# Layer-0 input projection: the z-gate epilogue moved onto its own background lane

A Trainium2 kernel in Tile, reviewed for correctness before it was run.

## The reference

~~~python
import math
import jax
import jax.numpy as jnp
from jax import lax
import numpy as np
D_MODEL = 2048
BATCH = 1
SEQ = 512
DEPTH = 2
N_A_LAYERS = DEPTH // 2
N_B_LAYERS = DEPTH - N_A_LAYERS
SSM_WIDTH = D_MODEL // 2
SSM_GROUP = 16
SSM_GROUPS = SSM_WIDTH // SSM_GROUP
SSM_STATE = 64
DT_MIN = 0.001
DT_MAX = 0.1
N_HEADS = 16
HEAD_DIM = 128
N_KV_HEADS = 4
HEADS_PER_KV = N_HEADS // N_KV_HEADS
ATTN_WIDTH = N_HEADS * HEAD_DIM
KV_WIDTH = N_KV_HEADS * HEAD_DIM
N_BRANCH = 3
CMP_BLOCK = 32
CMP_STRIDE = 16
SEL_BLOCK = 64
N_SELECT = 16
WINDOW = 512
Q_BLOCK = 64
B_IN_WIDTH = ATTN_WIDTH * (1 + N_BRANCH) + N_BRANCH * N_HEADS
LN_EPS = 1e-5
DEEPNORM_ALPHA = (2 * DEPTH) ** 0.25
DEEPNORM_BETA = (8 * DEPTH) ** -0.25
MASK_VALUE = -1e30
FORCE_SCORE = 1e6
kernel_name = "yoco_s5_nsa_deepnorm_trunk"
def layer_norm(x, g, b):
    x32 = x.astype(jnp.float32)
    mu = jnp.mean(x32, axis=-1, keepdims=True)
    var = jnp.mean(jnp.square(x32 - mu), axis=-1, keepdims=True)
    return ((x32 - mu) * lax.rsqrt(var + LN_EPS) * g.astype(jnp.float32) + b.astype(jnp.float32)).astype(x.dtype)
def _complex_linear_combine(e1, e2):
    a1r, a1i, b1r, b1i = e1
    a2r, a2i, b2r, b2i = e2
    return (a2r * a1r - a2i * a1i,
            a2r * a1i + a2i * a1r,
            a2r * b1r - a2i * b1i + b2r,
            a2r * b1i + a2i * b1r + b2i)
def s5_mixer(x, w_in, lam_re, lam_im, log_dt, b_re, b_im, c_re, c_im, d_skip, w_glu, b_glu, w_out):
    bsz, seq, _ = x.shape
    f32 = jnp.float32
    u, z = jnp.split(x @ w_in, 2, axis=-1)
    lr = lam_re.astype(f32)
    li = lam_im.astype(f32)
    dt = jnp.exp(log_dt.astype(f32))[:, None]
    mag = jnp.exp(lr * dt)
    ar = mag * jnp.cos(li * dt)
    ai = mag * jnp.sin(li * dt)
    inv_abs2 = 1.0 / (lr * lr + li * li)
    cr = ((ar - 1.0) * lr + ai * li) * inv_abs2
    ci = (ai * lr - (ar - 1.0) * li) * inv_abs2
    br = b_re.astype(f32)
    bi = b_im.astype(f32)
    bbar_r = cr[..., None] * br - ci[..., None] * bi
    bbar_i = cr[..., None] * bi + ci[..., None] * br
    ug = jnp.swapaxes(u, 0, 1).astype(f32).reshape(seq, bsz, SSM_GROUPS, SSM_GROUP)
    bu_r = jnp.einsum('lbgc,gpc->lbgp', ug, bbar_r)
    bu_i = jnp.einsum('lbgc,gpc->lbgp', ug, bbar_i)
    a_shape = (seq, 1, SSM_GROUPS, SSM_STATE)
    _, _, h_r, h_i = lax.associative_scan(
        _complex_linear_combine,
        (jnp.broadcast_to(ar, a_shape), jnp.broadcast_to(ai, a_shape), bu_r, bu_i),
        axis=0)
    y = (jnp.einsum('gcp,lbgp->lbgc', c_re.astype(f32), h_r)
         - jnp.einsum('gcp,lbgp->lbgc', c_im.astype(f32), h_i))
    y = jnp.swapaxes(y.reshape(seq, bsz, SSM_WIDTH), 0, 1).astype(x.dtype) + d_skip * u
    g = jax.nn.gelu(y)
    y = g * jax.nn.sigmoid(g @ w_glu + b_glu)
    return (y * jax.nn.silu(z)) @ w_out
def shared_kv(h, kv_w, pos_k, w1_k, w2_k, pos_v, w1_v, w2_v):
    bsz, seq, _ = h.shape
    kv = (h @ kv_w).reshape(bsz, seq, 2 * N_BRANCH, N_KV_HEADS, HEAD_DIM)
    k_c, v_c, k_s, v_s, k_w, v_w = [kv[:, :, i] for i in range(2 * N_BRANCH)]
    n_cmp = (seq - CMP_BLOCK) // CMP_STRIDE + 1
    idx = jnp.arange(n_cmp)[:, None] * CMP_STRIDE + jnp.arange(CMP_BLOCK)[None, :]
    def compress(t, pos, w1, w2):
        blk = t[:, idx] + pos[None, None, :, None, :]
        blk = jnp.moveaxis(blk, 3, 2).reshape(bsz, n_cmp, N_KV_HEADS, CMP_BLOCK * HEAD_DIM)
        return jax.nn.gelu(blk @ w1) @ w2
    return (compress(k_c, pos_k, w1_k, w2_k), compress(v_c, pos_v, w1_v, w2_v), k_s, v_s, k_w, v_w)
def masked_softmax(s, valid):
    s = jnp.where(valid, s, MASK_VALUE)
    m = jnp.max(s, axis=-1, keepdims=True)
    e = jnp.where(valid, jnp.exp(s - m), 0.0)
    return e / jnp.maximum(jnp.sum(e, axis=-1, keepdims=True), 1e-30)
def nsa_attention(q, k_cmp, v_cmp, k_slc, v_slc, k_win, v_win):
    bsz, seq = q.shape[:2]
    dtype = q.dtype
    f32 = jnp.float32
    n_q = seq // Q_BLOCK
    n_cmp = k_cmp.shape[1]
    n_sblk = seq // SEL_BLOCK
    n_sel = min(N_SELECT, n_sblk)
    scale = HEAD_DIM ** -0.5
    cmp_start = jnp.arange(n_cmp) * CMP_STRIDE
    cmp_end = cmp_start + CMP_BLOCK - 1
    sel_start = jnp.arange(n_sblk) * SEL_BLOCK
    overlap = ((cmp_start[:, None] < sel_start[None, :] + SEL_BLOCK)
               & (cmp_end[:, None] >= sel_start[None, :])).astype(f32)
    kb_s = k_slc.reshape(bsz, n_sblk, SEL_BLOCK, N_KV_HEADS, HEAD_DIM).transpose(0, 3, 1, 2, 4)
    vb_s = v_slc.reshape(bsz, n_sblk, SEL_BLOCK, N_KV_HEADS, HEAD_DIM).transpose(0, 3, 1, 2, 4)
    k_w_pad = jnp.pad(k_win, ((0, 0), (WINDOW, 0), (0, 0), (0, 0)))
    v_w_pad = jnp.pad(v_win, ((0, 0), (WINDOW, 0), (0, 0), (0, 0)))
    qg = q.reshape(bsz, n_q, Q_BLOCK, N_KV_HEADS, HEADS_PER_KV, HEAD_DIM).transpose(1, 0, 2, 3, 4, 5)
    gather_blocks = jax.vmap(jax.vmap(lambda blocks, ids: blocks[ids]))
    blk_ids = jnp.arange(n_sblk)
    def block_fn(args):
        i, qb = args
        t = i * Q_BLOCK + jnp.arange(Q_BLOCK)
        qb = qb * scale
        s = jnp.einsum('bqghd,bngd->bghqn', qb, k_cmp).astype(f32)
        p_cmp = masked_softmax(s, cmp_end[None, :] <= t[:, None])
        o_cmp = jnp.einsum('bghqn,bngd->bqghd', p_cmp.astype(dtype), v_cmp)
        imp = jnp.einsum('bghqn,nj->bgqj', p_cmp, overlap)
        cur = t // SEL_BLOCK
        future = blk_ids[None, :] > cur[:, None]
        forced = ((blk_ids[None, :] == 0) | (blk_ids[None, :] == cur[:, None])
                  | (blk_ids[None, :] == cur[:, None] - 1))
        imp = jnp.where(future, MASK_VALUE, jnp.where(forced, FORCE_SCORE, imp))
        _, sel = lax.top_k(imp, n_sel)
        ks = gather_blocks(kb_s, sel).reshape(bsz, N_KV_HEADS, Q_BLOCK, n_sel * SEL_BLOCK, HEAD_DIM)
        vs = gather_blocks(vb_s, sel).reshape(bsz, N_KV_HEADS, Q_BLOCK, n_sel * SEL_BLOCK, HEAD_DIM)
        pos = (sel[..., None] * SEL_BLOCK + jnp.arange(SEL_BLOCK)).reshape(bsz, N_KV_HEADS, Q_BLOCK, n_sel * SEL_BLOCK)
        valid = (pos <= t[None, None, :, None])[:, :, None]
        s = jnp.einsum('bqghd,bgqkd->bghqk', qb, ks).astype(f32)
        p = masked_softmax(s, valid)
        o_slc = jnp.einsum('bghqk,bgqkd->bqghd', p.astype(dtype), vs)
        kw = lax.dynamic_slice_in_dim(k_w_pad, i * Q_BLOCK, WINDOW + Q_BLOCK, axis=1)
        vw = lax.dynamic_slice_in_dim(v_w_pad, i * Q_BLOCK, WINDOW + Q_BLOCK, axis=1)
        kpos = i * Q_BLOCK - WINDOW + jnp.arange(WINDOW + Q_BLOCK)
        valid = ((kpos[None, :] <= t[:, None]) & (kpos[None, :] > t[:, None] - WINDOW)
                 & (kpos[None, :] >= 0))
        s = jnp.einsum('bqghd,bkgd->bghqk', qb, kw).astype(f32)
        p = masked_softmax(s, valid)
        o_win = jnp.einsum('bghqk,bkgd->bqghd', p.astype(dtype), vw)
        return o_cmp, o_slc, o_win
    o_cmp, o_slc, o_win = lax.map(block_fn, (jnp.arange(n_q), qg))
    def unblock(o):
        return o.transpose(1, 0, 2, 3, 4, 5).reshape(bsz, seq, N_HEADS, HEAD_DIM)
    return (unblock(o_cmp), unblock(o_slc), unblock(o_win))
def nsa_mixer(x, w_in, w_out, shared):
    bsz, seq, _ = x.shape
    proj = x @ w_in
    q = proj[..., :ATTN_WIDTH].reshape(bsz, seq, N_HEADS, HEAD_DIM)
    z = proj[..., ATTN_WIDTH:ATTN_WIDTH * (1 + N_BRANCH)].reshape(bsz, seq, N_BRANCH, N_HEADS, HEAD_DIM)
    gate = jax.nn.sigmoid(proj[..., ATTN_WIDTH * (1 + N_BRANCH):].reshape(bsz, seq, N_BRANCH, N_HEADS))
    o = jnp.stack(nsa_attention(q, *shared), axis=2)
    y = jnp.sum(gate[..., None] * o * jax.nn.silu(z), axis=2).reshape(bsz, seq, ATTN_WIDTH)
    return y @ w_out
def setup_inputs(seed: int = 0) -> dict:
    key = jax.random.key(seed)
    ks = jax.random.split(key, 24)
    nrm = jax.random.normal
    f32 = jnp.float32
    na, nb = N_A_LAYERS, N_B_LAYERS
    g, p, c, e = SSM_GROUPS, SSM_STATE, SSM_GROUP, SSM_WIDTH
    lam_im0 = math.pi * jnp.arange(p, dtype=f32)
    return {
        "x": nrm(ks[0], (BATCH, SEQ, D_MODEL), f32),
        "a_w_in": nrm(ks[1], (na, D_MODEL, 2 * e), f32) * D_MODEL ** -0.5,
        "a_lam_re": -0.5 + 0.01 * nrm(ks[2], (na, g, p), f32),
        "a_lam_im": lam_im0 + 0.01 * nrm(ks[3], (na, g, p), f32),
        "a_log_dt": jax.random.uniform(ks[4], (na, g), f32, math.log(DT_MIN), math.log(DT_MAX)),
        "a_b_re": nrm(ks[5], (na, g, p, c), f32) * (2 * c) ** -0.5,
        "a_b_im": nrm(ks[6], (na, g, p, c), f32) * (2 * c) ** -0.5,
        "a_c_re": nrm(ks[7], (na, g, c, p), f32) * p ** -0.5,
        "a_c_im": nrm(ks[8], (na, g, c, p), f32) * p ** -0.5,
        "a_d": nrm(ks[9], (na, e), f32),
        "a_w_glu": nrm(ks[10], (na, e, e), f32) * e ** -0.5,
        "a_b_glu": 0.01 * nrm(ks[11], (na, e), f32),
        "a_w_out": nrm(ks[12], (na, e, D_MODEL), f32) * e ** -0.5 * DEEPNORM_BETA,
        "kv_w": nrm(ks[13], (D_MODEL, 2 * N_BRANCH * KV_WIDTH), f32) * D_MODEL ** -0.5,
        "cmp_pos_k": 0.02 * nrm(ks[14], (CMP_BLOCK, HEAD_DIM), f32),
        "cmp_w1_k": nrm(ks[15], (CMP_BLOCK * HEAD_DIM, HEAD_DIM), f32) * (CMP_BLOCK * HEAD_DIM) ** -0.5,
        "cmp_w2_k": nrm(ks[16], (HEAD_DIM, HEAD_DIM), f32) * HEAD_DIM ** -0.5,
        "cmp_pos_v": 0.02 * nrm(ks[17], (CMP_BLOCK, HEAD_DIM), f32),
        "cmp_w1_v": nrm(ks[18], (CMP_BLOCK * HEAD_DIM, HEAD_DIM), f32) * (CMP_BLOCK * HEAD_DIM) ** -0.5,
        "cmp_w2_v": nrm(ks[19], (HEAD_DIM, HEAD_DIM), f32) * HEAD_DIM ** -0.5,
        "b_w_in": nrm(ks[20], (nb, D_MODEL, B_IN_WIDTH), f32) * D_MODEL ** -0.5,
        "b_w_out": nrm(ks[21], (nb, ATTN_WIDTH, D_MODEL), f32) * ATTN_WIDTH ** -0.5 * DEEPNORM_BETA,
        "ln_g": 1.0 + 0.01 * nrm(ks[22], (DEPTH, D_MODEL), f32),
        "ln_b": 0.01 * nrm(ks[23], (DEPTH, D_MODEL), f32),
    }
def reference(x, a_w_in, a_lam_re, a_lam_im, a_log_dt, a_b_re, a_b_im, a_c_re, a_c_im, a_d,
              a_w_glu, a_b_glu, a_w_out, kv_w, cmp_pos_k, cmp_w1_k, cmp_w2_k, cmp_pos_v,
              cmp_w1_v, cmp_w2_v, b_w_in, b_w_out, ln_g, ln_b):
    shared = None
    for layer in range(DEPTH):
        if layer < N_A_LAYERS:
            i = layer
            y = s5_mixer(x, a_w_in[i], a_lam_re[i], a_lam_im[i], a_log_dt[i], a_b_re[i], a_b_im[i],
                         a_c_re[i], a_c_im[i], a_d[i], a_w_glu[i], a_b_glu[i], a_w_out[i])
        else:
            i = layer - N_A_LAYERS
            y = nsa_mixer(x, b_w_in[i], b_w_out[i], shared)
        x = layer_norm(DEEPNORM_ALPHA * x + y, ln_g[layer], ln_b[layer])
        if layer == N_A_LAYERS - 1:
            shared = shared_kv(x, kv_w, cmp_pos_k, cmp_w1_k, cmp_w2_k, cmp_pos_v, cmp_w1_v, cmp_w2_v)
    return x
_drawn_inputs = setup_inputs
def setup_inputs(seed=0):
    import zlib
    import numpy as np
    out = dict(_drawn_inputs(seed))
    spreads = {}
    factors = {'a_lam_re': 64.0,
     'a_lam_im': 64.0,
     'a_log_dt': 64.0,
     'a_b_re': 64.0,
     'a_b_im': 64.0,
     'a_c_re': 64.0,
     'a_c_im': 64.0,
     'a_w_glu': 2.672,
     'a_b_glu': 36.62,
     'cmp_pos_k': 8.0,
     'cmp_w1_k': 5.115,
     'cmp_w2_k': 5.123,
     'cmp_pos_v': 32.387,
     'ln_g': 4.018,
     'ln_b': 3.925}
    for name, (base, spread) in spreads.items():
        noise = np.random.default_rng([zlib.crc32(name.encode()), seed]).standard_normal(out[name].shape)
        drawn = base * np.exp(spread * noise) if base else spread * noise
        out[name] = jnp.asarray(drawn.astype(out[name].dtype))
    for name, factor in factors.items():
        out[name] = (out[name] * factor).astype(out[name].dtype)
    return out
~~~

## The kernel before

This version passed the check below.

Parts that the change does not touch are left out, as marked.

~~~python
import math
from collections import deque
from contextlib import ExitStack
import numpy as np
import concourse.bass as bass
import concourse.tile as tile
from concourse import mybir
from concourse.masks import make_identity
F32 = mybir.dt.float32
F32R = mybir.dt.float32r
I32 = mybir.dt.int32
AF = mybir.ActivationFunctionType
OP = mybir.AluOpType
AX = mybir.AxisListType
PSUM = bass.MemoryType.PSUM
DRAM = bass.MemoryType.DRAM
T = 512
D = 2048
KD = D // 128
E = 1024
KE = E // 128
G = 64
GP = 8
L = 8
NCH = T // L
NH = 16
NKV = 4
ALPHA = 4.0 ** 0.25
LN_EPS = 1e-5
NEG = -1e30
MAGIC = 12582912.0
class Weights:
    RAW, HL = 3, 3
# ... lines 34 to 40 left out
    def _dma(self):
        i = self.nd
        ap = self.units[i]
        t = self.pool.tile([128, 1024], F32, tag="wr", name="wr", bufs=self.RAW)
# ... lines 45 to 48 left out
    def _split(self):
# ... lines 50 to 52 left out
        if i in self.side:
            pool, k = self.side[i]
            t = pool.tile([128, k, 2 * (n // k)], F32R, name="wside")
# ... lines 56 to 63 left out
        hl = pool.tile([128, 2, 1024], F32R, tag="hl" + tag, name="hl", bufs=bufs)
# ... lines 65 to 82 left out
    def get(self, i, ahead=2, loads=RAW - 1):
        self.ahead(i + ahead, loads)
        return self.hl.pop(i)
class Background:
    def __init__(self, lanes, in_turn=False):
        self.order = (lambda i: i) if in_turn else (lambda i: self.ready[i])
# ... lines 89 to 91 left out
    def add(self, lane, gen):
        self.lanes[lane].append(gen)
    def advance(self, lane):
        q, ended = self.lanes[lane], False
        while q:
# ... lines 97 to 107 left out
    def step(self):
        for lane in sorted(range(len(self.lanes)), key=self.order):
            if self.advance(lane):
                return True
        return False
    def tick(self, n=3, most=1):
        self.now += n
        for lane in sorted(range(len(self.lanes)), key=self.order):
            if self.ready[lane] <= self.now and self.advance(lane):
                most -= 1
                if not most:
# ... lines 119 to 123 left out
GAP = 18
REST = 21
GS = (12, 24, 24, 24, 24, 21, 24)
GC = (18, 18, 18)
GV = (24, 24, 24, 24, 24, 24)
LANES = (0, 2, 3, 1)
TICK = (3, 1)
def emit(tc, A, out):
    nc = tc.nc
    V, S, P, PE, SP = nc.vector, nc.scalar, nc.gpsimd, nc.tensor, nc.sync
# ... lines 134 to 160 left out
    with ExitStack() as top:
        const = top.enter_context(tc.tile_pool(name="const", reuse_waits="tile", bufs=1))
        wp = top.enter_context(tc.tile_pool(name="wp", reuse_waits="tile", bufs=1))
        xp = top.enter_context(tc.tile_pool(name="xp", reuse_waits="tile", bufs=1))
        dram = top.enter_context(tc.tile_pool(name="dram", bufs=1, space=DRAM))
        W = Weights(nc, wp, units)
# ... lines 167 to 169 left out
        sz_d = dram.tile([KE, 128, T], F32, name="sz_d")
        x1_d = dram.tile([4, 128, D], F32, name="x1_d")
        y_d = dram.tile([NH, 128, T], F32, name="y_d")
# ... lines 173 to 179 left out
        with ExitStack() as sc:
            y.pool = sc.enter_context(tc.tile_pool(name="yr", reuse_waits="tile", bufs=5, side="right"))
            project_out(c, sc, index["b_w_out"], OUT1, NH, y.h, y.l, y.prep, x1_d, A["ln_g"][1], A["ln_b"][1], out, False)
class Core:
    def __init__(self, tc, A, W, index, const, xp):
        self.tc, self.nc, self.A, self.W, self.index, self.xp = tc, tc.nc, A, W, index, xp
        self.ident = const.tile([128, 128], F32, name="ident")
        make_identity(self.nc, self.ident)
    def mm3(self, o, sh, sl, mh, ml, start, stop):
        PE = self.nc.tensor
# ... lines 190 to 253 left out
PAD = 16 * (L - 1)
class S5:
    def __init__(self, c, sc, gT, bg):
        tc = c.tc
        self.bg, self.U = bg, {}
        self.u_d = c.dram.tile([8, GP, 16, L, NCH], F32, name="u_d")
        self.y_d = c.dram.tile([8, L, 16, GP, NCH], F32, name="ys_d")
        self.c, self.tc, self.nc, self.A, self.ident, self.gT = c, tc, tc.nc, c.A, c.ident, gT
        self.p1 = sc.enter_context(tc.tile_pool(name="s5p", reuse_waits="tile", bufs=1, side="right"))
        self.tb = sc.enter_context(tc.tile_pool(name="s5t", reuse_waits="tile", bufs=1, side="right"))
        self.ps = sc.enter_context(tc.tile_pool(name="s5ps", reuse_waits="tile", bufs=1, space=PSUM, side="right"))
# ... lines 265 to 268 left out
        self.k_d = c.dram.tile([8, GP, 16, PAD + 128], F32, name="k_d")
        zero = self.tb.tile([64, PAD], F32, tag="ta", name="zero")
# ... lines 271 to 273 left out
    def load(self, ct):
        if ct >= 8 or ct in self.raw:
            return
        raw = self.tb.tile([128, 4, GP, 16], F32, tag="raw", name="raw", bufs=2)
        self.nc.gpsimd.dma_start(raw, self.A["bc"][ct])
        dk = self.tb.tile([16, GP, 16], F32, tag="dk", name="dk", bufs=2)
        self.nc.gpsimd.dma_start(dk, self.A["d"][ct].partition_broadcast(16))
        self.raw[ct] = raw, dk
    def params(self):
        nc, A, p1 = self.nc, self.A, self.p1
        V, S, P, SP = nc.vector, nc.scalar, nc.gpsimd, nc.sync
        scratch = self.tb.tile([128, 18, G], F32, tag="W1", name="scratch", bufs=2)
        pw = self.tb.tile([128, 17 * G], F32, tag="tb", name="pw")
# ... lines 287 to 294 left out
        sg = p1.tile([128, 1], F32, name="sg")
# ... lines 296 to 309 left out
        self.load(0)
        self.bg.add(2, self.turns(cs, sn, e, ld, dt, x, th, new("tf"), new("tg")))
        yield
        X = pw[:, 512:].rearrange("p (g n) -> p g n", n=9)
        Y = p1.tile([128, G, 9], F32, name="Y")
        Xs = p1.tile([128, G, 9], F32, name="Xs")
# ... lines 316 to 328 left out
        cr = p1.tile([128, G], F32, name="cr")
        sci = p1.tile([128, G], F32, name="sci")
# ... lines 331 to 361 left out
        m8 = p1.tile([128, G], F32, name="m8")
# ... lines 363 to 367 left out
    def turns(self, cs, sn, c, u0, u1, u2, u3, d, e):
        P, p1 = self.nc.gpsimd, self.p1
        RB = p1.tile([128, 2, G, 8], F32, name="RB")
        RA = p1.tile([128, 2, G, 4], F32, name="RA")
# ... lines 372 to 398 left out
        t = self.tb.tile([128, 2, G, 8], F32, tag="rt1", name="rtmp")
# ... lines 400 to 416 left out
        self.nsb = p1.tile([128, G, 8], F32, name="nsb")
# ... lines 418 to 420 left out
    def rotation(self, ct):
        V, S, tb = self.nc.vector, self.nc.scalar, self.tb
        gs = slice(ct * GP, ct * GP + GP)
        M = NCH // 2
        CS = tb.tile([128, 2, GP, NCH], F32, tag="CS", name="CS")
        t = tb.tile([128, 2, GP, M], F32, tag="rt1", name="rt1")
# ... lines 427 to 438 left out
    def tables(self, ct):
        nc, tb = self.nc, self.tb
        V, S, P, PE, SP = nc.vector, nc.scalar, nc.gpsimd, nc.tensor, nc.sync
        gs = slice(ct * GP, ct * GP + GP)
        t = {}
        def new(nm, shape, bufs=1, tag=None):
            t[nm] = tb.tile([128] + shape, F32, tag=tag or nm, name=nm, bufs=bufs)
# ... lines 446 to 464 left out
        kd = tb.tile([16, GP, 16], F32, tag="kd", name="kd")
# ... lines 466 to 477 left out
                 for z in (ta, tb_))
        s8 = [128, GP, 16, 8]
        V.tensor_tensor(Q, self.Xs[:, gs, 0:8].unsqueeze(2).to_broadcast(s8), B1s.unsqueeze(3).to_broadcast(s8), OP.mult)
        yield
        V.tensor_tensor(qb, self.Y[:, gs, 0:8].unsqueeze(2).to_broadcast(s8), B2s.unsqueeze(3).to_broadcast(s8), OP.mult)
        yield
        kp = tb.tile([16, GP, L, 16], F32, tag="kp", name="kp")
        kps = self.ps.tile([16, GP * 128], F32, tag="y", name="kps")
        for g in range(GP):
            PE.matmul(kps[:, g * 128:g * 128 + 128], B1[:, g], W1[:, g, 0:8], start=True, stop=True)
            if g == 3:
                yield
        S.copy(kp, kps.rearrange("p (g j c) -> p g j c", g=GP, j=L))
        yield
        V.tensor_tensor(Q, Q, qb, OP.subtract)
        yield
        V.tensor_tensor(kp[:, :, 0], kp[:, :, 0], kd, OP.add)
        SP.dma_start(self.k_d[ct, :, :, PAD:].rearrange("g c n -> c g n"), kp.rearrange("p g j c -> p g (j c)"))
        yield
        Tz = new("Tz", [GP, L, 16], 2)
        n = PAD + 128
        for g in range(GP):
            band = self.k_d[ct, g, 0, 0:128].unsqueeze(0)
            SP.dma_start(Tz[:, g].rearrange("p t c -> p (t c)"),
                         bass.AP(band.tensor, band.offset, [[n, 16], [16, L], [1, 128]]))
        Bst = new("Bst", [GP, 128])
        for half in range(2):
            qps = self.ps.tile([128, 4, 128], F32, tag="tp", name="qps", bufs=2)
            for g in range(4):
                PE.transpose(qps[:, g], Q[:, half * 4 + g].rearrange("p c s -> p (c s)"), self.ident)
            S.copy(Bst[:, half * 4:half * 4 + 4], qps)
        self.tab[ct] = t
        yield
    def bring(self, ct):
        SP = self.nc.sync
        yield 12
        while self.summed < ct - 2:
            yield False
        U = self.tb.tile([128, GP, NCH], F32, tag="U", name="U", bufs=2)
        SP.dma_start(U, self.u_d[ct].rearrange("g c s k -> (c s) g k"))
        self.U[ct] = U
        yield 2
    def land(self, ct):
        yield 12
        self.nc.sync.dma_start(self.gT[:, ct].rearrange("p (s k) -> p s k", s=L),
                                self.y_d[ct].rearrange("s c g k -> (c g) s k"))
        yield 12
        self.done = ct
        yield 2
    def apply(self, ct):
        nc, tb = self.nc, self.tb
        V, S, P, PE, SP = nc.vector, nc.scalar, nc.gpsimd, nc.tensor, nc.sync
        U, t = self.U.pop(ct), self.tab.pop(ct)
        C, Sn = self.rot.pop(ct)
        def turn(o, x, y, op):
            for i in (0, 64):
                V.tensor_tensor(o[i:i + 64], x[i:i + 64], y[64 - i:128 - i], op)
        s1 = self.ps.tile([128, GP, NCH], F32, tag="s1", name="s1", bufs=2)
        for g in range(GP):
            PE.matmul(s1[:, g], t["Bst"][:, g], U[:, g], start=True, stop=True)
            if g == 3:
                yield
        e1 = tb.tile([128, GP, NCH], F32, tag="e1", name="e1")
        e2 = tb.tile([128, GP, NCH], F32, tag="e2", name="e2")
        H = tb.tile([128, GP, NCH], F32, tag="H", name="H")
        M8 = tb.tile([128, GP, NCH], F32, tag="M8", name="M8")
        V.memset(M8[:, :, 0:1], 0.0)
        S.copy(M8[:, :, 1:], self.m8[:, ct * GP:ct * GP + GP].unsqueeze(2).to_broadcast([128, GP, NCH - 1]))
        yield
        V.tensor_tensor(e1, s1, C, OP.mult)
        V.tensor_tensor(e2, s1, Sn, OP.mult)
        turn(e1, e1, e2, OP.subtract)
        def fl(z):
            return z.rearrange("p g k -> p (g k)")
        V.tensor_tensor_scan(fl(H), fl(M8), fl(e1), 0.0, OP.mult, OP.add)
        yield
        n = NCH - 1
        V.memset(e1[:, :, 0:1], 0.0)
        V.tensor_tensor(e1[:, :, 1:], H[:, :, :n], C[:, :, :n], OP.mult)
        V.tensor_tensor(e2[:, :, 1:], H[:, :, :n], Sn[:, :, :n], OP.mult)
        turn(e1[:, :, 1:], e1[:, :, 1:], e2[:, :, 1:], OP.add)
        yield
        ys = self.ps.tile([128, GP, NCH], F32, tag="s1", name="yps", bufs=2)
        for g in range(GP):
            PE.matmul(ys[:, g], t["Tz"][:, g].rearrange("p t c -> p (t c)"), U[:, g], start=True, stop=False)
            PE.matmul(ys[:, g], t["W1"][:, g, 1:9].rearrange("p t c -> p (t c)"), e1[:, g], start=False, stop=True)
            if g % 2 and g < 7:
                yield
        self.summed = ct
        gy = tb.tile([128, GP, NCH], F32, tag="H", name="gy")
        S.activation(gy, ys, AF.Gelu_apprx_tanh)
        S.dma_start(self.y_d[ct].rearrange("s c g k -> (s c) g k"), gy)
        self.bg.add(2, self.land(ct))
        yield
    def chain(self):
        yield from paced(self.params(), PACE)
        t, p, r = self.tables(0), self.tables(1), self.rotation(0)
        for what in START:
            if what == "r":
                while not self.turned:
                    yield False
                next(r)
            elif what == "b":
                while not self.banks:
                    yield False
            elif what in "tp":
                next({"t": t, "p": p}[what])
            yield SLOT
        for ct in range(8):
            while ct not in self.U:
                yield False
            a = self.apply(ct)
            r = self.rotation(ct + 1) if ct < 7 else iter(())
            t = p
            p = self.tables(ct + 2) if ct < 6 else iter(())
            for step in CYCLE.split():
                for what in step:
                    next({"a": a, "t": t, "p": p, "r": r}[what], None)
                yield SLOT
XL_DVE = (0, 1, 10, 11, 12, 13, 14, 15)
TPACE = 2
PACE = 9
DMA_FROM = 9
EARLY = 2
ESPLIT = -4
UA = 1
SLOT = 3
START = 'ttttttb....ttttt.rprppp'
CYCLE = 'a a t a t a tt rt t ar t a a p a p ap p'
L0_TILES = [('u', 4), ('z', 0), ('u', 5), ('z', 1), ('u', 6), ('z', 2), ('z', 3), ('u', 7), ('z', 4), ('z', 5), ('z', 6), ('z', 7)]
def layer0_in(c, sc, sz_d):
    tc, nc, A, W, index, mm3, split = c.tc, c.nc, c.A, c.W, c.index, c.mm3, c.split
    V, S, P, PE, SP = nc.vector, nc.scalar, nc.gpsimd, nc.tensor, nc.sync
    xh = c.xp.tile([128, KD, T], F32R, tag="xh", name="xh")
    xl = c.xp.tile([128, KD, T], F32R, tag="xl", name="xl")
    left = ExitStack()
    g_p = left.enter_context(tc.tile_pool(name="gp", reuse_waits="tile", bufs=1))
    gT = g_p.tile([128, KE, T], F32, name="gT")
    pj = left.enter_context(tc.tile_pool(name="pj", reuse_waits="tile", bufs=2, space=PSUM))
    right = ExitStack()
    st = right.enter_context(tc.tile_pool(name="st", reuse_waits="tile", bufs=1, side="right"))
    bg = Background(3)
    s5 = S5(c, right, gT, bg)
    def z_out(n, ps):
        z = st.tile([128, T], F32, tag="z", name="z", bufs=2)
        S.activation(z, ps, AF.Tanh, scale=0.5)
        V.scalar_tensor_tensor(z, z, 1.0, ps, OP.add, OP.mult)
        SP.dma_start(sz_d[n], z)
    def u_out(n, ps):
        S.copy(gT[:, n].rearrange("p (s k) -> p s k", s=L), ps.rearrange("p (k s) -> p s k", s=L)[:, ::-1])
    def u_back(n):
        S.dma_start(s5.u_d[n].rearrange("g c s k -> (g c) (s k)"), gT[:, n])
        bg.add(1, s5.bring(n))
    def by_time(a):
        return a.rearrange("p (s k) -> p k s", s=L)
    def split_g(k):
        split(by_time(gT[:, k]), *(z.rearrange("p (k s) -> p k s", s=L) for z in gs[k]))
    spare = ("z", "z", "U", "U", "e1", "e2", "H")
    xr = {}
    def load_x(k):
        if k < KD:
            i = k % len(spare)
            pool = st if i < 2 else s5.tb
            xr[k] = pool.tile([128, T], F32, tag=spare[i], name="xr", bufs=spare.count(spare[i]))
            SP.dma_start(xr[k], A["xT"][k])
    bg.add(0, s5.chain())
    pss = [pj.tile([128, T], F32, tag="ps", name="ps") for _ in range(2)]
    pss += [s5.ps.tile([128, T], F32, tag="tp", name="ps", bufs=2) for _ in range(2)]
    load_x(0)
    W.ahead(0, 0)
    for k in (1, 2):
        load_x(k)
    for u, ks in enumerate([(0,), (1,)] + [(k, k + 1) for k in range(2, KD, 2)]):
        h, l = W.get(u, 0, 1)
        for k in ks:
            load_x(k + 3)
            x = xr.pop(k)
            S.copy(xh[:, k], x)
            (V if k in XL_DVE else P).tensor_tensor(xl[:, k], x, xh[:, k].bitcast(F32), OP.subtract)
            if k == ks[-1]:
                W.ahead(u + 1)
            for n in range(4):
                lo = 512 * (k - ks[0]) + 128 * n
                ns = slice(lo, lo + 128)
                mm3(pss[n], h[:, ns], l[:, ns], xh[:, k], xl[:, k], k == 0, k == KD - 1)
                bg.tick()
    for n in range(4):
        u_out(n, pss[n])
        if n == UA:
            W.ahead(10)
    for n in range(4):
        u_back(n)
    s5.banks = True
    gs = [tuple(g_p.tile([128, T], F32R, tag=f"g{k}{z}", name="g") for z in "hl") for k in range(EARLY)]
    for what in L0_TILES:
        if what == L0_TILES[ESPLIT]:
            for k in range(EARLY):
                split_g(k)
        ps = pj.tile([128, T], F32, tag="ps", name="ps")
        for u in range(2):
            h, l = W.get(index[what] + u, 1)
            for k in range(8):
                if k == 2:
                    W.ahead(index[what] + u + 2)
                kk = 8 * u + k
                ks = slice(k * 128, k * 128 + 128)
                mm3(ps, h[:, ks], l[:, ks], xh[:, kk], xl[:, kk], kk == 0, kk == 15)
                bg.tick(3, 2)
        n = what[1]
        if what[0] == "u":
            u_out(n, ps)
            u_back(n)
        else:
            z_out(n, ps)
    gh = c.xp.tile([128, KE, T], F32R, tag="xh", name="gh")
    gl = c.xp.tile([128, KE, T], F32R, tag="xl", name="gl")
    gs += [(gh[:, k], gl[:, k]) for k in range(EARLY, KE)]
    pss, hls = [], []
    for n in range(2):
        pss.append(pj.tile([128, T], F32, tag="ps", name="ps"))
        hls.append(W.get(index["w_glu", n], 1))
    for k in range(KE):
        while s5.done < k:
            bg.step()
        if k >= EARLY:
            split_g(k)
        for n in range(2):
            h, l = hls[n]
            ks = slice(k * 128, k * 128 + 128)
            mm3(pss[n], h[:, ks], l[:, ks], *gs[k], k == 0, k == KE - 1)
        bg.tick(6)
    bg.drain()
    right.close()
    c.first = c.scope.enter_context(tc.tile_pool(name="first", reuse_waits="tile", bufs=1, side="right")).tile([128, 2, T], F32, name="first")
    yscope = ExitStack()
    y_p = yscope.enter_context(tc.tile_pool(name="yp", reuse_waits="tile", bufs=1, side="right"))
    yh = y_p.tile([128, KE, T], F32R, name="yh")
    yl = y_p.tile([128, KE, T], F32R, name="yl")
    gt = left.enter_context(tc.tile_pool(name="gst", reuse_waits="tile", bufs=2))
    bias = gt.tile([128, KE], F32, name="bias", bufs=1)
    SP.dma_start(bias, A["b_glu"])
    S.activation(bias, bias, AF.Copy, scale=0.5)
    zs = {}
    def load_z(n):
        if n < KE:
            zs[n] = gt.tile([128, T], F32, tag="z", name="z", bufs=3)
            SP.dma_start(zs[n], sz_d[n])
    load_z(0)
    load_z(1)
    for n in range(KE):
        load_z(n + 2)
        if n < 2:
            ps = pss[n]
        else:
            h, l = W.get(index["w_glu", n])
            ps = pj.tile([128, T], F32, tag="ps", name="ps")
            for k in range(KE):
                ks = slice(k * 128, k * 128 + 128)
                mm3(ps, h[:, ks], l[:, ks], *gs[k], k == 0, k == KE - 1)
        z = zs.pop(n)
        zk = z.rearrange("p (k s) -> p k s", s=L)
        V.scalar_tensor_tensor(zk, zk, 0.25, by_time(gT[:, n]), OP.mult, OP.mult)
        sig = gt.tile([128, T], F32, tag="sig", name="sig")
        S.activation(sig, ps, AF.Tanh, scale=0.5, bias=bias[:, n:n + 1])
        V.scalar_tensor_tensor(sig, sig, 1.0, z, OP.add, OP.mult)
        split(sig, yh[:, n], yl[:, n])
    left.close()
    return yh, yl, yscope
OUT0 = [(cc, (0, 1, 2, 3)) for cc in range(4)]
OUT1 = [(cc, (0, 1, 2, 3)) for cc in range(4)]
def project_out(c, sc, u0, steps, K, yh, yl, prep, x_res, ln_g, ln_b, x_out, turn):
    tc, nc, W, mm3, split, ident = c.tc, c.nc, c.W, c.mm3, c.split, c.ident
    V, S, P, PE, SP = nc.vector, nc.scalar, nc.gpsimd, nc.tensor, nc.sync
    st = sc.enter_context(tc.tile_pool(name="ost", reuse_waits="tile", bufs=1))
    pj = sc.enter_context(tc.tile_pool(name="opj", reuse_waits="tile", bufs=6, space=PSUM))
    pt = sc.enter_context(tc.tile_pool(name="opt", reuse_waits="tile", bufs=2, space=PSUM))
    n_u = K // 2
    u1 = u0 + len(steps) * n_u
    for i in range(2):
        W.extra[u1 - 4 + i] = (st, "x", 2)
        if turn:
            W.extra[u1 + 1 + i] = (st, "x", 2)
    gb = st.tile([128, D], F32, name="gb")
    bb = st.tile([128, D], F32, name="bb")
    P.dma_start(gb, ln_g.partition_broadcast(128))
    P.dma_start(bb, ln_b.partition_broadcast(128))
    v = st.tile([128, 4, D], F32, name="v")
    stats = st.tile([128, 4, 4, 6], F32, name="stats")
    mv = st.tile([128, 4, 2], F32, name="mv")
    rs = st.tile([128, 4, 3], F32, name="rs")
    eps = st.tile([128, 1], F32, name="eps")
    P.memset(eps, LN_EPS)
    if turn:
        W.pool_units.update(u1 + i for i in OPOOL)
    res = {}
    xq = [(cc, t) for cc, ts in steps for t in ts]
    def load_res():
        if xq:
            cc, t = xq.pop(0)
            xr = st.tile([128, 512], F32, tag="xr", name="xr", bufs=3)
            SP.dma_start(xr, x_res[t, :, cc * 512:cc * 512 + 512])
            res[cc, t] = xr
    for _ in range(3):
        load_res()
    def add(cc, t, ps):
        cs = slice(cc * 512, cc * 512 + 512)
        V.scalar_tensor_tensor(v[:, t, cs], res.pop((cc, t)), ALPHA, ps, OP.mult, OP.add)
        V.bn_stats(stats[:, t, cc], v[:, t, cs])
        load_res()
    if turn:
        xh = c.xp.tile([128, KD, T], F32R, tag="xh", name="x1h")
        xl = c.xp.tile([128, KD, T], F32R, tag="xl", name="x1l")
    turned = [0] * 4
    fg = FG[turn]
    def finish(t):
        V.bn_aggr(mv[:, t], stats[:, t])
        r, q, nb = (rs[:, t, i:i + 1] for i in range(3))
        S.activation(r, mv[:, t, 1:2], AF.Sqrt, bias=eps)
        vs, gs, bs = ([z[:, cc * 512:cc * 512 + 512] for cc in range(4)] for z in (v[:, t], gb, bb))
        how = LN_HOW[turn][t]
        late = []
        early = [cc for cc in range(4) if how[cc] != "p"]
        for i, cc in enumerate(early):
            V.scalar_tensor_tensor(vs[cc], vs[cc], mv[:, t, 0:1], gs[cc], OP.subtract, OP.mult)
            if i % 2:
                yield fg[0]
            if i == (len(early) - 1 if turn else 1):
                V.reciprocal(r, r)
                V.tensor_scalar(q, mv[:, t, 1:2], LN_EPS, r, OP.add, OP.mult)
                V.tensor_scalar(q, q, r, -0.5, OP.mult, OP.mult)
                V.tensor_scalar(r, q, 1.5, r, OP.add, OP.mult)
                if "p" in how:
                    V.tensor_scalar(nb, mv[:, t, 0:1], r, -1.0, OP.mult, OP.mult)
        for cc in sorted(range(4), key=lambda cc: "pmd".index(how[cc])):
            if how[cc] == "d":
                V.scalar_tensor_tensor(vs[cc], vs[cc], r, bs[cc], OP.mult, OP.add)
            elif how[cc] == "m":
                S.activation(vs[cc], vs[cc], AF.Copy, scale=r)
                P.tensor_tensor(vs[cc], vs[cc], bs[cc], OP.add)
            else:
                S.activation(vs[cc], vs[cc], AF.Identity, scale=r, bias=nb)
                P.tensor_tensor(vs[cc], vs[cc], gs[cc], OP.mult)
                P.tensor_tensor(vs[cc], vs[cc], bs[cc], OP.add)
            if not turn:
                o = x_out[t, :, cc * 512:cc * 512 + 512]
                if how[cc] == "d":
                    SP.dma_start(o, vs[cc])
                elif POUT:
                    P.dma_start(o, vs[cc])
                else:
                    late.append((o, vs[cc]))
            yield fg[1]
        if not turn:
            for o, z in late:
                SP.dma_start(o, z)
# ... lines 833 to 836 left out
        for cc in range(4):
            tp = pt.tile([128, 4, 128], F32, name="tp")
# ... lines 839 to 844 left out
            turned[t] += 1
    bg = Background(4, True)
    def done(cc, t, ps):
        add(cc, t, ps)
        if cc == 3:
            bg.add(t, finish(t))
            bg.advance(t)
    for step, (cc, tiles) in enumerate(steps):
        us = u0 + step * n_u
        ps = {t: pj.tile([128, 512], F32, tag="ps", name="ps") for t in tiles}
        def part(u, t, h, l):
            for k2 in range(2):
# ... lines 857 to 859 left out
                mm3(ps[t], yh[:, k, ts], yl[:, k, ts], h[:, ks], l[:, ks], k == 0, k == K - 1)
                bg.tick(3, 2)
        last = 4 if step == len(steps) - 1 else 0
        for u in range(n_u - last):
# ... lines 864 to 879 left out
    if not turn:
        bg.drain()
        return
    ps = [pj.tile([128, T], F32, tag="ps", name="ps") for _ in range(2)]
    hl = [W.get(u1 + i, 3 - i) for i in range(4)]
    for half in range(2):
        ts = slice(256 * half, 256 * half + 256)
        while min(turned[2 * half:2 * half + 2]) < 4:
            bg.step()
        for n in range(2):
            for kk in range(KD):
                h, l = hl[2 * n + kk // 8]
                ks = slice(kk % 8 * 128, kk % 8 * 128 + 128)
                mm3(ps[n][:, ts], h[:, ks], l[:, ks], xh[:, kk, ts], xl[:, kk, ts], kk == 0, kk == KD - 1)
                bg.tick(1.5)
    bg.drain()
    for n in range(2):
        S.copy(c.first[:, n], ps[n])
    return xh, xl
POUT = 0
FG = {True: (9, 1, 9, 6), False: (4, 3)}
LN_HOW = {True: ('pddp', 'dppd', 'mdmm', 'dmmm'), False: ('ppdd', 'ppdd', 'ppdd', 'pddd')}
OPOOL = (0, 1, 2, 3)
TWO = 11
YOUT = 1
# ... lines 905 to 922 left out
OFF = {3: 0, 2: 512, 1: 896}
SCORES = (
# ... lines 925 to 932 left out
class Attention:
    def __init__(self, c, sc, y_d):
# ... lines 935 to 937 left out
        self.st = sc.enter_context(tc.tile_pool(name="ast", reuse_waits="tile", bufs=1, side="right"))
        self.pp = sc.enter_context(tc.tile_pool(name="aps", reuse_waits="tile", bufs=1, space=PSUM, side="right"))
        nc, st = tc.nc, self.st
        V, P = nc.vector, nc.gpsimd
        self.causal = st.tile([128, 128], F32, name="causal")
# ... lines 943 to 945 left out
        self.cadd = st.tile([128, 4, 32], F32, name="cadd")
        self.cval = st.tile([128, 4, 32], F32, name="cval")
# ... lines 948 to 951 left out
        self.gate = st.tile([128, 4, 48], F32, name="gate")
# ... lines 953 to 959 left out
    def gates(self, gt):
        yield
        gps = self.pp.tile([128, 4, 96], F32, tag="pt", name="gps", bufs=2)
# ... lines 963 to 972 left out
    def kc_tiles(self, c, pool):
        V, S, P, SP = self.nc.vector, self.nc.scalar, self.nc.gpsimd, self.nc.sync
        self.cp = pool
        kh = pool.tile([128, 16, 130], F32R, tag=f"kch{c}", name="kch")
        kl = pool.tile([128, 16, 130], F32R, tag=f"kcl{c}", name="kcl")
        pos = pool.tile([128, 32], F32, tag=f"pos{c}", name="pos")
# ... lines 979 to 981 left out
        w2 = pool.tile([128, 128], F32, tag=f"w2{c}", name="w2")
        P.dma_start(w2, self.A["cmp_w2"][c])
        w2h = pool.tile([128, 128], F32R, tag=f"w2h{c}", name="w2h")
        w2l = pool.tile([128, 128], F32R, tag=f"w2l{c}", name="w2l")
# ... lines 986 to 998 left out
    def compress(self, c, i, W, u):
        PE = self.nc.tensor
        kh, kl = self.kc[c]
        if i == 0:
            self.cps[c] = self.pp.tile([128, 2, 2, 128], F32, tag=f"o{c}", name="cps")
# ... lines 1004 to 1015 left out
    def compress_end(self, c):
        V, S, P, PE = self.nc.vector, self.nc.scalar, self.nc.gpsimd, self.nc.tensor
        st, cp, mm3, split = self.st, self.cp, self.mm3, self.split
        o = self.cps.pop(c)
        a = cp.tile([126, 2, 128], F32, tag="ca", name="ca")
# ... lines 1021 to 1023 left out
        ap = self.pp.tile([128, 2, 126], F32, tag="pt", name="cap", bufs=2)
        for half in range(2):
            PE.transpose(ap[:, half], a[:, half], self.ident[0:126, 0:126])
        at = cp.tile([128, 126], F32, tag="cat", name="cat")
        b = cp.tile([128, 1], F32, tag="cb", name="cb")
        t = cp.tile([128, NKV, 32], F32, tag="ct", name="ct")
# ... lines 1030 to 1035 left out
        th = cp.tile([128, NKV, 3, 32], F32R, tag="cth", name="cth")
        tl = cp.tile([128, NKV, 3, 32], F32R, tag="ctl", name="ctl")
# ... lines 1038 to 1042 left out
        p2 = self.pp.tile([128, 4, 128], F32, tag="pt", name="p2", bufs=2)
        if c == 0:
            mm3(p2[:, 0], w2h, w2l, th[:, :, 0], tl[:, :, 0], True, True)
            kc = st.tile([128, NKV, 2, 32], F32R, name="kcmp")
# ... lines 1047 to 1050 left out
        else:
# ... lines 1052 to 1054 left out
            vc = st.tile([96, NKV, 128], F32R, name="vcmp")
# ... lines 1056 to 1063 left out
    def kv_in(self, c, g, ps):
        st, S = self.st, self.nc.scalar
        if c % 2 == 0:
            if g not in self.keys:
                self.keys[g] = [st.tile([128, 2 * T + 32], F32R, tag=f"keys{z}", name="keys", bufs=2) for z in "hl"]
# ... lines 1069 to 1076 left out
        vt = st.tile([128, T], F32, tag="vt", name="vt", bufs=2)
        S.copy(vt, ps)
        def turn():
            yield
            tp = self.pp.tile([128, 4, 128], F32, tag="pt", name="tp", bufs=2)
            for i in range(4):
                self.nc.tensor.transpose(tp[:, i], vt[:, i * 128:i * 128 + 128], self.ident)
            vh = st.tile([128, 4, 128], F32R, tag=f"vh{c}", name="vh", bufs=2)
            vl = st.tile([128, 4, 128], F32R, tag=f"vl{c}", name="vl", bufs=2)
# ... lines 1086 to 1089 left out
    def q_in(self, h, ps):
        st = self.wk
        qh = st.tile([128, T], F32R, tag="qh", name="qh", bufs=3)
        ql = st.tile([128, T], F32R, tag="ql", name="ql", bufs=3)
# ... lines 1094 to 1096 left out
    def z_in(self, b, h, ps):
        z = self.wk.tile([128, T], F32, tag=f"z{b}", name="z", bufs=2)
# ... lines 1099 to 1101 left out
    def add(self, b, h, o):
        V, P = self.nc.vector, self.nc.gpsimd
        z = self.z.pop((b, h))
        if h not in self.y:
            y = self.wk.tile([128, T], F32, tag="y", name="y", bufs=2)
# ... lines 1107 to 1119 left out
    def scores(self, h):
        V, S = self.nc.vector, self.nc.scalar
# ... lines 1122 to 1127 left out
        pc = st.tile([128, 4, 32], F32, tag="pc", name="pc", bufs=2)
        m = st.tile([128, 2, 4], F32, tag="m", name="m", bufs=2)
        for gap, (b, blocks, last) in zip(GS, SCORES):
            yield from self.need(lambda: all(self.past_p[i] >= h - len(b) for i in b))
            for i in b:
                if len(b) > 1:
                    if i == 1:
                        first = st.tile([128, 2, 128], F32, tag="p0", name="p0", bufs=2)
                    self.p[h, i] = {0: first[:, i - 1]}
                    self.sums[h, i] = st.tile([128, 4], F32, tag=f"r{i}", name="r", bufs=2)
                elif 1 not in self.p[h, i]:
                    p = st.tile([128, 1152], F32, tag=f"p{i}", name="p")
                    self.p[h, i].update({j: p[:, OFF[j]:OFF[j] + 128 * (j + 1)] for j in (1, 2, 3)})
            s = pp.tile([128, 512], F32, tag="s", name="s", bufs=2)
# ... lines 1142 to 1171 left out
    def cmp(self, h):
        V, S, P, PE, SP = self.nc.vector, self.nc.scalar, self.nc.gpsimd, self.nc.tensor, self.nc.sync
# ... lines 1174 to 1177 left out
        p3 = st.tile([128, 4, 3, 32], F32, tag="p3", name="p3")
        m = st.tile([128, 4], F32, tag="mc", name="mc")
        r = st.tile([128, 4], F32, tag="rc", name="rc")
# ... lines 1181 to 1194 left out
        tp = pp.tile([128, 512], F32, tag="pt", name="tp", bufs=2)
        for i in range(4):
            PE.transpose(tp[0:96, 128 * i:128 * i + 128], p3[:, i].rearrange("p z n -> p (z n)"), ident)
        ph = st.tile([96, 512], F32R, name="pch")
# ... lines 1199 to 1203 left out
        o = pp.tile([128, T], F32, tag=f"o{slot}", name="o")
# ... lines 1205 to 1208 left out
    def full(self, h, b):
        V, S, P, PE, SP = self.nc.vector, self.nc.scalar, self.nc.gpsimd, self.nc.tensor, self.nc.sync
# ... lines 1211 to 1223 left out
        for j in range(5):
            if j < 4:
                n = 128 * (4 - j)
                tp = pp.tile([128, 512], F32, tag="pt", name="tp", bufs=2)
# ... lines 1228 to 1230 left out
                ph = st.tile([128, 512], F32R, tag=f"ph{b}", name="ph", bufs=2)
                pl = st.tile([128, 512], F32R, tag=f"pl{b}", name="pl", bufs=2)
# ... lines 1233 to 1236 left out
            if j > 0:
                if o is None:
                    yield from self.need(lambda: self.outs and self.turn(h))
                    slot = self.outs.pop()
                    o = pp.tile([128, T], F32, tag=f"o{slot}", name="o")
# ... lines 1242 to 1249 left out
SCALE = 128.0 ** -0.5
def layer1_in(c, sc, seq, xh, xl, y_d):
    tc, nc, A, W, index, mm3, split = c.tc, c.nc, c.A, c.W, c.index, c.mm3, c.split
    V, S, P, PE, SP = nc.vector, nc.scalar, nc.gpsimd, nc.tensor, nc.sync
    pj = sc.enter_context(tc.tile_pool(name="pj1", reuse_waits="tile", bufs=2, space=PSUM))
    at = Attention(c, sc, y_d)
    W.ahead(index[seq[2]] + 1)
    bg = Background(4)
    cscope = ExitStack()
    cp = cscope.enter_context(tc.tile_pool(name="cmpp", reuse_waits="tile", bufs=1))
# ... lines 1260 to 1264 left out
    for what in seq[2:]:
        u0 = index[what]
        if what[0] == "gate":
            w = W.get(u0)
            ps = pj.tile([128, T], F32, tag="ps", name="ps")
# ... lines 1270 to 1275 left out
            gt = cp.tile([96, T], F32, name="gt")
            S.copy(gt, ps[0:96])
            bg.add(2, at.gates(gt))
            continue
        if what[0] == "cmp":
            at.compress(what[1], what[2], W, u0)
            if what[2] == 3:
                bg.add(1 + what[1], at.compress_end(what[1]))
            continue
        if what == seq[-1]:
            y = Heads(c, y_d, at.wk)
        ps = pj.tile([128, T], F32, tag="ps", name="ps")
        for u in range(2):
            h, l = W.get(u0 + u)
            for k in range(8):
                kk = 8 * u + k
                ks = slice(k * 128, k * 128 + 128)
                mm3(ps, h[:, ks], l[:, ks], xh[:, kk], xl[:, kk], kk == 0, kk == 15)
                bg.tick(*TICK)
        if what == ("q", 0):
            bg.drain()
            cscope.close()
            at.wk = sc.enter_context(tc.tile_pool(name="awk", reuse_waits="tile", bufs=1))
        if what == seq[-1]:
            y.begin()
        while not at.ready(what):
            assert bg.step(), what
        if what[0] == "kv" and what[1] < 2:
            if what[2] == 0:
                at.kc_tiles(what[1], cp)
            at.kc_in(what[1], what[2], ps)
        elif what[0] == "kv":
            t = at.kv_in(what[1], what[2], ps)
            if t is not None:
                bg.add(0, t)
        elif what[0] == "q":
            at.q_in(what[1], ps)
            for lane, gen in zip(LANES, (at.cmp(what[1]), at.scores(what[1]), at.full(what[1], 1),
                                         at.full(what[1], 2))):
                bg.add(lane, gen)
        else:
            at.z_in(what[1], what[2], ps)
    bg.drain()
    return y
class Heads:
# ... lines 1321 to 1324 left out
    def load(self, k):
        if k < NH:
            self.yr[k] = self.first.tile([128, T], F32, tag=("qh", "ql")[k % 2], name="yr", bufs=3) if k < 4 else \
                self.pool.tile([128, T], F32, tag="yr", name="yr")
            self.c.nc.sync.dma_start(self.yr[k], self.y_d[k])
    def begin(self):
        self.h = self.c.xp.tile([128, NH, T], F32R, tag="xh", name="y1h")
        self.l = self.c.xp.tile([128, NH, T], F32R, tag="xl", name="y1l")
# ... lines 1333 to 1340 left out
def tiles_by_column(w):
    K, N = w.shape
    return np.ascontiguousarray(
        w.reshape(K // 1024, 8, 128, N // 128, 128).transpose(3, 0, 2, 1, 4)).reshape(-1, 128, 1024)
def tiles_by_row(w):
    K, N = w.shape
# ... lines 1347 to 1381 left out
def build(nc, arrays):
    A = {n: nc.dram_tensor(n, a.shape, mybir.dt.from_np(a.dtype), kind="ExternalInput").ap()
         for n, a in arrays.items()}
    out = nc.dram_tensor("out", (4, 128, D), F32, kind="ExternalOutput").ap()
# ... lines 1386 to 1398 left out
~~~

## The change

The silu gate of each z column tile is finished in two steps, a Tanh on the scalar engine and then a fused multiply on the vector engine followed by a store to `sz_d`. The change turns `z_out` into a generator on a fourth background lane. The Tanh is issued as soon as the projection ends, and the vector step and store follow a few matmuls later. The vector queue then need not stand waiting for the scalar engine while the S5 chain has work for it.

~~~diff
--- before.py
+++ after.py
@@ -615,15 +615,17 @@
     gT = g_p.tile([128, KE, T], F32, name="gT")
     pj = left.enter_context(tc.tile_pool(name="pj", reuse_waits="tile", bufs=2, space=PSUM))
     right = ExitStack()
     st = right.enter_context(tc.tile_pool(name="st", reuse_waits="tile", bufs=1, side="right"))
-    bg = Background(3)
+    bg = Background(4)
     s5 = S5(c, right, gT, bg)
     def z_out(n, ps):
         z = st.tile([128, T], F32, tag="z", name="z", bufs=2)
         S.activation(z, ps, AF.Tanh, scale=0.5)
+        yield 9
         V.scalar_tensor_tensor(z, z, 1.0, ps, OP.add, OP.mult)
         SP.dma_start(sz_d[n], z)
+        yield 1
     def u_out(n, ps):
         S.copy(gT[:, n].rearrange("p (s k) -> p s k", s=L), ps.rearrange("p (k s) -> p s k", s=L)[:, ::-1])
     def u_back(n):
         S.dma_start(s5.u_d[n].rearrange("g c s k -> (g c) (s k)"), gT[:, n])
@@ -687,9 +689,10 @@
         if what[0] == "u":
             u_out(n, ps)
             u_back(n)
         else:
-            z_out(n, ps)
+            bg.add(3, z_out(n, ps))
+            bg.advance(3)
     gh = c.xp.tile([128, KE, T], F32R, tag="xh", name="gh")
     gl = c.xp.tile([128, KE, T], F32R, tag="xl", name="gl")
     gs += [(gh[:, k], gl[:, k]) for k in range(EARLY, KE)]
     pss, hls = [], []
~~~

## The check

The check is the build for the chip, then a run in the instruction-level simulator with its race detector on. The run must end, and the outputs must be finite and agree with the reference within bounds. The ways it can end:

A. it passes
B. a data race: two accesses to the same memory (SBUF, PSUM or DRAM) that nothing orders, a PSUM bank conflict among them
C. a semaphore race: a wait that different increments can meet, or an increment or clear that is not ordered with a wait and can change what the wait sees
D. deadlock or hang: instructions wait on each other for ever, whether the build finds the cycle, the simulator stops, or the run times out
E. NaN or inf turns up in an output or on the way
F. wrong values: finite, but they differ from the reference by more than the check allows
G. a read of memory that was never written or still holds another tile's data, or an access out of bounds
H. the build refuses the kernel: no space, an operand or instruction that the hardware rules do not allow, or a check of the builder such as low-precision accumulation
I. the chip stops the program with an error

## The review, before the run

**Generator and lane.** `n` and `ps` are parameters, so each generator keeps its own tile and no late binding of loop variables occurs. `Background(4)` covers the index used by `bg.add(3, ...)`. Gaps of 9 and 1 are already used by `FG`, so they are legal yields. Safe.

**Is every generator finished?** The first step runs at once through `bg.advance(3)` if the lane is empty. A tile gives 16 ticks of `bg.tick(3, 2)`, which is 48 units against a gap of 9. Lanes are served oldest-ready first, so lane 3 cannot starve that long. Its second half and its end are over before the next z tile, even for the run z4 to z7. The last one, z7, is finished in the w_glu loop or at latest by `bg.drain()`. That call stands before `right.close()` (pool `st`, tile `z`) and before `left.close()` (pool `pj`, tile `ps`). Safe.

**`sz_d`.** All eight stores are traced before `load_z(0)`, which comes after `bg.drain()`. The read-after-write on each `sz_d[n]` is tracked as before.

**`z`, tag "z", bufs=2.** ScalarE writes it, VectorE updates it in place, and the SP queue reads it. Each pair is a tracked dependency on one tile. The third z tile waits for the first tile's store, which needs nothing later.

**`ps`, tag "ps", bufs=2 in `pj`.** This place deserves the least trust.
- For z0 to z6 the vector read is traced during the next tile's matmuls, before the tile after that takes the slot.
- For z7 the w_glu loop ticks 6 per k with `most=1`. The vector read (gap 9) is therefore normally traced after the k=0 matmuls of `pss[0]` and `pss[1]`.
- `pss[0]` takes z6's bank, which is free. `pss[1]` needs z7's bank, whose release now depends on an instruction traced later.
- That instruction needs only z7's `ps` and its `z`, whose slot was taken by the Tanh already traced. It depends on nothing from `pss`, `gs`, `gT` or the S5 chain.
- The scheduler may run ready work past a blocked first write, so VectorE reads z7's bank and releases it, and then `pss[1]` starts. A cycle would need strict trace order on PE and VectorE together, with `apply` work in between, and, as far as the printed code shows, the scheduler does not impose that.
- Dependencies are kept per tile, so the late read is not mistaken for a read of `pss[1]`.

**Bank conflicts.** A `[128, 512]` fp32 tile fills one bank. The Tanh and the multiply both read it, but `z` orders them. The next matmul in the bank waits for the release.

**Trace order of the S5 work.** `split_g(k)` for `k < EARLY` at `L0_TILES[ESPLIT]` has no `s5.done` guard, so `land(0)` and `land(1)` must already be traced there.
- That point is at 64·3 + 8·48 = 576 units.
- `banks` opens at about 192. The 16 slots left in `START` end near 245 if `params` is through by then.
- A `CYCLE` is 18 slots, or 54 units, and `land` is added at about slot 15. The second landing DMA is then traced near 360 to 370.
- Lane 3 can cost the other lanes a tick now and then. Four z tiles come before this point, so the loss is at most about 24 units against a margin near 200. The length of `params` is hidden, which leaves a small doubt.
- Later columns are guarded by `while s5.done < k: bg.step()`. An extra lane only adds harmless steps to it.

**Space, shapes, numerics.** No tile is added and no operand changes. The arithmetic is the same.

Chances: A 0.88, B 0.01, C 0.01, D 0.05, E 0.005, F 0.025, G 0.01, H 0.01, I 0.00.

Forecast: A

## The result

The version passed the check. It also gave the right result on a Trainium2 chip.

## An earlier try

An earlier version of this change deadlocked:

~~~text
DeadlockException: Deadlock detected!
Tile ps_1277 (needed by I-1278, InstMatmult from kernel.py::190) is waiting for a slot of tag 'ps' (without tag= or offset=, a tile's tag is its name) of pool 'pj' (bufs=2); all of that tag's slots are held by ps_1114, ps_800.
If the tiles on a line above must be live at the same time, raise bufs= for their tag or give some of them another tag.
  line 1398, in kernel: build(nc, arrays)
  line 1389, in build: with tile.TileContext(nc) as tc:
~~~

From that version to this one:

~~~diff
--- before.py
+++ after.py
@@ -610,19 +610,19 @@
     V, S, P, PE, SP = nc.vector, nc.scalar, nc.gpsimd, nc.tensor, nc.sync
     xh = c.xp.tile([128, KD, T], F32R, tag="xh", name="xh")
     xl = c.xp.tile([128, KD, T], F32R, tag="xl", name="xl")
     left = ExitStack()
     g_p = left.enter_context(tc.tile_pool(name="gp", reuse_waits="tile", bufs=1))
     gT = g_p.tile([128, KE, T], F32, name="gT")
     pj = left.enter_context(tc.tile_pool(name="pj", reuse_waits="tile", bufs=2, space=PSUM))
     right = ExitStack()
     st = right.enter_context(tc.tile_pool(name="st", reuse_waits="tile", bufs=1, side="right"))
-    bg = Background(3)
+    bg = Background(4)
     s5 = S5(c, right, gT, bg)
     def z_out(n, ps):
         z = st.tile([128, T], F32, tag="z", name="z", bufs=2)
         S.activation(z, ps, AF.Tanh, scale=0.5)
         yield 9
         V.scalar_tensor_tensor(z, z, 1.0, ps, OP.add, OP.mult)
         SP.dma_start(sz_d[n], z)
         yield 1
     def u_out(n, ps):
@@ -684,20 +684,20 @@
                 kk = 8 * u + k
                 ks = slice(k * 128, k * 128 + 128)
                 mm3(ps, h[:, ks], l[:, ks], xh[:, kk], xl[:, kk], kk == 0, kk == 15)
                 bg.tick(3, 2)
         n = what[1]
         if what[0] == "u":
             u_out(n, ps)
             u_back(n)
         else:
-            bg.add(1, z_out(n, ps))
-            bg.advance(1)
+            bg.add(3, z_out(n, ps))
+            bg.advance(3)
     gh = c.xp.tile([128, KE, T], F32R, tag="xh", name="gh")
     gl = c.xp.tile([128, KE, T], F32R, tag="xl", name="gl")
     gs += [(gh[:, k], gl[:, k]) for k in range(EARLY, KE)]
     pss, hls = [], []
     for n in range(2):
         pss.append(pj.tile([128, T], F32, tag="ps", name="ps"))
         hls.append(W.get(index["w_glu", n], 1))
     for k in range(KE):
         while s5.done < k:
~~~

## Which parts matter

Each of these was run through the same check:

- the change without its part at lines 619 to 619 (from `bg = Background(3)`) of the kernel before: was refused by the build ("IndexError: list index out of range /   line 1391, in build: emit(tc, A, out) /   line 174, in emit: yh, yl, yscope = layer0_in(c, sc, sz_d)")
- the change without its part at lines 691 to 691 (from `z_out(n, ps)`) of the kernel before: produced NaN or inf ("NonfiniteError: sz_d_73 has 65536 nan elements, 100%")

## Why

**The lane decides it.** The earlier try differs from this version only in the lane. It used `bg.add(1, z_out(n, ps))` with `Background(3)`; this version uses lane 3 of `Background(4)`. The first deadlocked and the second passed.

**What lane 1 already holds.** `u_back` puts `s5.bring(n)` there, and each one must pass the loop `while self.summed < ct - 2: yield False`. In the printed code `summed` is set near the end of `apply`. A `z_out` queued behind `bring(4)` therefore waits until `apply(2)` has set `summed` to 2. `bg.advance(1)` then steps the lane's head rather than the new generator, as the `deque` and the loop head of `advance` suggest; the body is left out. Even the Tanh would stay untraced.

**The slots.** Tag `ps` of `pj` has two slots.
- In code order the two holders come first: `ps_800` and `ps_1114` were written by their matmuls.
- The waiter is next: `ps_1277`, first written by a matmul in `mm3` (line 190).
- If the holders are z tiles, their last readers, the Tanh and the multiply, come last, behind the waiting `bring`.
- The waiter then waits for the holders' release, and the release hangs on work traced after the waiter. A u tile cannot be postponed this way, because `u_out` copies it at once.

**Why a lane of its own holds.** With lane 3 empty, `bg.advance(3)` traces the Tanh at once. The multiply is due 9 units later, at about the third `bg.tick(3, 2)` of the next projection. A tile lasts 16 · 3 = 48 units, so in code order z0 to z6 give up their bank well before the tile after next claims it. Nothing in lane 3 waits on the S5 chain.

**The last tile.** For z7 the multiply follows the first matmuls of `pss[1]` in code, because no `bg.tick` stands between `bg.advance(3)` and those matmuls, and the loop on `s5.done` should need no step at k=0. `pss[1]` can claim only z7's bank while z6's is taken by `pss[0]`. The pass shows that such a late release is not fatal by itself: the multiply needs only z7's `ps` and its own `z`.

**Draining and order.** `bg.drain()` precedes `right.close()`, `left.close()` and `load_z(0)`. All stores to `sz_d` are therefore traced before they are read and before the pools close.

**The two parts left out.**
- Without `Background(4)` the build stops with `IndexError: list index out of range`, since lane 3 does not exist.
- With the plain call `z_out(n, ps)` the generator is created and never stepped. `sz_d` is never written, and the run ends in `sz_d_73 has 65536 nan elements, 100%`. Both parts are needed.

**Not settled.** The message names no loop trip, so which projections the three tiles belong to is open. No data dependency visible in the printed code ties the delayed Tanh to the waiting matmul. What kept the scheduler from running it first is not shown; a fixed order on the engines with the S5 work in between would explain it. A gap longer than a tile in lane 3 was not run.

## On a chip

This version also gave the right result on a Trainium2 chip, which agrees with the simulator pass. Whether the later multiply saves any time is not shown by anything here.

## The review in hindsight

The forecast was right. The step that decided it was counting the gap of 9 against 48 units per tile and finding that nothing in lane 3 waits on `pss`, `gs`, `gT` or the S5 chain. Seeing that `bg.drain()` stands before the pools close and before `load_z(0)` closed another risk.

One sentence was loose and one rested on the printed code alone. "The vector read (gap 9) is therefore normally traced after the k=0 matmuls" is true but not exact: the first tick adds only 6, so without a `bg.step()` the read is due after the k=1 matmuls. The conclusion does not depend on it.

That "the scheduler does not impose that" rested on the printed code alone. If the holders in the earlier try were z tiles, it stopped in a similar shape, a release traced behind S5 work, so reordering past a blocked first write may have limits. The stronger argument was that no generator in lane 3 is held by an S5 wait, so for z0 to z6 the release is traced before the bank is claimed again. For z7 S5 work may still be traced between the claim and the release, and there the pass is the evidence. The review did not compare this with lane 1, where `bring` waits on `summed`; that comparison would have shown why the new lane is needed.

## What to carry to other kernels

When the last read of a PSUM tile is moved into a queued generator, check what stands ahead of it in that queue. If a predecessor can wait on other work, later tiles of the same tag may claim slots in code before the release, as the deadlock of the run on lane 1 suggests. Count the delay against the time until the slot is next claimed. After a function is turned into a generator, check that every call site hands it to something that steps it; a plain call does nothing and leaves its output unwritten.
